# A change to a kernel

A Trainium2 kernel in raw Bass. Each change is traced through the code before it is run; then its result is given, and at the end why.

## The inputs

From the reference program:

~~~python
D_MODEL = 1024
BATCH = 1
SEQ = 512
DEPTH = 1
HEAD_DIM = 128
MIX_WIDTH = D_MODEL
GDN_WIDTH = MIX_WIDTH // 2
RET_WIDTH = MIX_WIDTH - GDN_WIDTH
GDN_HEADS = GDN_WIDTH // HEAD_DIM
RET_HEADS = RET_WIDTH // HEAD_DIM
SHORT_CONV = 4
FFN_CONV = 3
D_FF = ((8 * D_MODEL // 3 + 255) // 256) * 256
CHUNK = 64
RET_ROPE_BASE = 10000.0
EPS = 1e-6
IN_SPLITS = (GDN_WIDTH, GDN_WIDTH, GDN_WIDTH, GDN_WIDTH, GDN_HEADS, GDN_HEADS,
             RET_WIDTH, RET_WIDTH, RET_WIDTH, RET_WIDTH)
IN_COLS = 4 * GDN_WIDTH + 2 * GDN_HEADS + 4 * RET_WIDTH
DEPTH_2 = 2
HEAD_DIM_2 = 64
Q_HEADS = 8
KV_HEADS = 2
GROUP = Q_HEADS // KV_HEADS
ATTN_WIDTH = Q_HEADS * HEAD_DIM_2
KV_WIDTH = KV_HEADS * HEAD_DIM_2
WINDOW = 128
BLOCK = 128
POOL_WIDTH = D_MODEL - ATTN_WIDTH
POOL_WINDOWS = (2, 4, 8, 16)
POOL_GROUPS = len(POOL_WINDOWS)
POOL_GC = POOL_WIDTH // POOL_GROUPS
EVEN_IN = ATTN_WIDTH + 2 * KV_WIDTH + ATTN_WIDTH + POOL_WIDTH + POOL_WIDTH
CONV_WIDTH = D_MODEL
CONV_K = 31
def setup_inputs(seed=0):
    out = dict(first_inputs(seed))
    for name, value in second_inputs(seed + 1).items():
        if name != "x":
            out[name + "_2"] = value
    return out
def setup_inputs(seed=0):
    import zlib
    import numpy as np
    out = dict(_drawn_inputs(seed))
    spreads = {}
    factors = {'gdn_norm_w': 4.504, 'mlp_norm_w': 2.939, 'a_sinks_2': 3.802, 'c_ln_b_2': 4.766}
    for name, (base, spread) in spreads.items():
        noise = np.random.default_rng([zlib.crc32(name.encode()), seed]).standard_normal(out[name].shape)
        drawn = base * np.exp(spread * noise) if base else spread * noise
        out[name] = __import__('jax').numpy.asarray(drawn.astype(out[name].dtype))
    for name, factor in factors.items():
        out[name] = (out[name] * factor).astype(out[name].dtype)
    return out
~~~

## The kernel

This version passes the check below. Parts that the changes do not touch are left out, as marked.

~~~python
import math
from contextlib import ExitStack
import numpy as np
import concourse.bass as bass
from concourse import mybir
P = 128
S = 512
D = 1024
KT = D // P
NB = S // P
H = 4
GW = H * P
# ... lines 13 to 31 left out
MUL, ADD, SUB = ALU.mult, ALU.add, ALU.subtract
# ... lines 33 to 90 left out
def build(nc, a, const, out):
    ctx = ExitStack()
    with ctx:
        base = (nc.sbuf_base + 31) // 32 * 32
        def at(name, shape, dt, off):
            return nc.alloc_sbuf_tensor_at(name, shape, dt, offset=base + off)
        def sem(name):
            return ctx.enter_context(nc.semaphore(name))
        RAW = at("raw", [P, 2, KT, 256], F32, 0)
        WH = at("w_hi", [P, 4, 4, P], F32R, 16384)
        WL = at("w_lo", [P, 4, 4, P], F32R, 24576)
        XA = at("x_a", [P, KT, 2, S], F32R, 32768)
        AR = 65536
        G = 204800
        IDENT = at("ident", [P, P], F32, G)
        ONES = at("ones", [P, P], F32, G + 512)
        RSTD = at("rstd", [P, S], F32, G + 1024)
        ACC = at("acc", [P, S], F32, G + 3072)
        PAR = at("params", [P, NPAR], F32, G + 5120)
        VEC = PAR[:, 0:NVEC]
        GCW = PAR[:, 88:136].rearrange("p (i t) -> p i t", i=4)
        MCW = PAR[:, 136:268].rearrange("p (i t) -> p i t", i=3)
        DCW = PAR[:, 272:520].rearrange("p (i t) -> p i t", i=CK)
        RCOL = at("rstd_col", [P, NB], F32, G + 7200)
        CB = at("const_bias", [P, 4], F32, G + 7232)
        KQ = at("kq", [P, H, 2, S], F32, AR)
        V = at("v", [P, H, S], F32, AR + 16384)
        RV = at("ret_v", [P, H, NB, P], F32, AR + 24576)
        XT = at("x_t", [P, KT, S], F32, AR + 16384)
        GT = at("gates", [P, 8, S], F32, AR + 32768)
        M = at("m", [P, NB * H, P], F32, AR + 32768)
        T = at("t", [P, NB * H, P], F32, AR + 40960)
        TT = at("tt", [P, NB * H, P], F32, AR + 49152)
# ... lines 124 to 130 stand in the diff
        VB = at("vb", [P, H, P], F32, AR + 81920)
        KB = at("kb", [P, H, P], F32, AR + 83968)
        KD = at("kd", [P, H, P], F32, AR + 86016)
        NW = at("nw", [P, H, P], F32, AR + 88064)
        UU = at("uu", [P, H, P], F32, AR + 90112)
        QD = at("qd", [P, H, P], F32, AR + 92160)
        ST8 = at("state", [P, H, P], F32, AR + 94208)
        CS = at("cos_sin", [P, 2, S], F32, AR + 96256)
        DR = at("ret_decay", [P, H, S], F32, AR + 100352)
        RQ = at("rq", [P, 2, S], F32, AR + 108544)
        RK = at("rk", [P, 2, S], F32, AR + 112640)
        RS = at("ret_s", [P, 2, S], F32, AR + 116736)
        SC = at("scratch", [P, 4, S], F32, AR + 124960)
        MASK = at("masks", [P, 3 * P + 6 * 64], F32, AR + 133152)
        AB = at("ab", [16, S], F32, AR + 136224)
        ABR = at("ab_raw", [P, KT, 8], F32, AR + 138272)
        SM = at("small", [P, 12, 16], F32, G + 7264)
        ABW = at("ab_hi_lo", [P, KT, 16], F32R, AR + 116736)
        ABT = SM[:, 0:2, :].rearrange("p a b -> p (a b)").rearrange("p (c e) -> p c e", e=8)
        UPPER = MASK[:, 0:P]
        LOWER = MASK[:, P:2 * P]
        BLOCK = MASK[:, 2 * P:3 * P]
        EYEB = MASK[:, 3 * P:3 * P + BK]
        BLOCK32 = MASK[:, 3 * P + BK:3 * P + BK + 32]
        DQ = at("blocks_cut", [P, NB * H, 32], F32, AR + 73728)
        DH = at("blocks_half", [P, NB * H, 16], F32, AR + 73728 + 2048)
        DB = at("blocks", [P, NB * H, BK], F32, AR + 73728 + 3072)
        XD = at("blocks_inv", [P, NB * H, BK], F32, AR + 73728 + 4096)
        XS = at("row_spread", [P, NB * H, BK], F32, AR + 73728 + 5120)
        XP = at("row_product", [P, NB * H, BK], F32, AR + 73728 + 6144)
        GG = SM[:, 2, :]
# ... lines 162 to 216 left out
        PS = ctx.enter_context(nc.psum_tensor("ps", [P, 8, S], F32))
        MX = PS[:, 4:8, :]
        MEAN = CT[:, 0, :]
        RPOST = PS[:, 6, :]
        YT = (PS[:, 5, :], PS[:, 7, :])
        DSUM = SQ3[:, 0, :]
        SSUM = SQ3[:, 1, :]
        LOGVAR = LSQ[:, 0, :]
        OFFSUM = PS[:, 7, :]
        RLN = PS[:, 6, :]
        raw_in = [sem("raw_in0"), sem("raw_in1")]
        w_hi, w_lo = sem("w_hi_ready"), sem("w_lo_ready")
        half_done = sem("half_done")
        bank_free = sem("bank_free")
        op_src, op_hi, op_lo = sem("op_src"), sem("op_hi"), sem("op_lo")
        sq_ready, acc_done = sem("sq_ready"), sem("acc_done")
        sqw_ready, accw_done = sem("weighted_sq_ready"), sem("weighted_acc_done")
        pre0_mean, pre0_rstd = sem("pre0_mean_ready"), sem("pre0_rstd_ready")
        stat_filled, rstd_ready = sem("stat_filled"), sem("rstd_ready")
        dchain, achain, gchain = sem("dve_step"), sem("act_step"), sem("pool_step")
        x_in = [sem("x_in%d" % k) for k in range(KT)]
        first_in = [sem("first_weights_in0"), sem("first_weights_in1")]
        par_in, taps_in = sem("norm_weights_in"), sem("conv_taps_in")
        dr_in, out_done = sem("ret_decay_in"), sem("out_done")
        c2_in, x2_in, ali_in = sem("const2_in"), sem("x2_in"), sem("alibi_in")
        ident_in = sem("ident_in")
        head_in, head_hi, head_lo = sem("head_weights_in"), sem("head_hi_ready"), sem("head_lo_ready")
        ones_ready = sem("ones_ready")
        conv_ready, silu_done = sem("gdn_conv_ready"), sem("gdn_silu_done")
# ... lines 246 to 252 stand in the diff
        dmm_ready, dexp, dt_ready = sem("dmm_ready"), sem("decay_exp"), sem("dt_ready")
        g_filled, m_ready, qk_filled = sem("g_filled"), sem("m_ready"), sem("qk_filled")
        qkt_ready, t2_ready = sem("qkt_ready"), sem("t2_ready")
        blocks_cut = sem("blocks_cut")
        tt_filled, tt_ready = sem("tt_filled"), sem("tt_ready")
        xp_filled, xs_ready = sem("xp_filled"), sem("xs_ready")
        txp_filled, upd_done = sem("txp_filled"), sem("upd_done")
        t_filled, t_taken = sem("t_filled"), sem("t_taken")
        rot_ready = sem("ret_rotated")
        rs_filled, rs_ready = sem("ret_s_filled"), sem("ret_s_ready")
        ro_filled, ro_ready = sem("ret_o_filled"), sem("ret_o_ready")
        rsq_ready, rssq_filled, rr_ready = sem("ret_sq"), sem("ret_ssq_filled"), sem("ret_rstd")
        tok_filled, tokv_ready, tokk_ready = sem("tok_filled"), sem("tok_v_ready"), sem("tok_k_ready")
        nw_filled, nw_ready = sem("nw_filled"), sem("nw_ready")
        u_filled, u_ready = sem("u_filled"), sem("u_ready")
        qd_ready = sem("qd_ready")
        so_filled, o_ready, s_ready = sem("so_filled"), sem("gdn_o_ready"), sem("state_ready")
        gate_done, head_gated = sem("gate_silu"), sem("head_gated")
        ff_conv, ff_silu = sem("ff_conv"), sem("ff_silu")
        sc_filled, sc_ready, p_exp, p_ready = (sem("scores_filled"), sem("scores_max"),
                                               sem("probs_exp"), sem("probs_ready"))
        pt_filled, pt_ready = sem("pt_filled"), sem("pt_ready")
        ov_filled, ov_taken = sem("att_o_filled"), sem("att_o_taken")
        pool_ready, py_filled, py_taken = sem("pooled_ready"), sem("pool_y_filled"), sem("pool_y_taken")
        ff_prod, ff_hi, ff_lo = sem("ff_product"), sem("ff_hi"), sem("ff_lo")
        sig_done = sem("sigmoid_done")
        tap_rounded, tap_parts = sem("tap_hi_ready"), sem("tap_parts_ready")
        tapw_ready, glu_ready = sem("tap_weights_ready"), sem("glu_ready")
        g_hi, g_lo = sem("glu_hi_ready"), sem("glu_lo_ready")
# ... lines 282 to 293 left out
        def f32(ap):
            return ap.bitcast(F32)
# ... lines 296 to 299 left out
        def _(sp):
# ... lines 301 to 331 left out
            sp.dma_start(ALD[:, 0:4], a["gdn_a_log"][0].rearrange("(a n) -> a n", a=1)
                         .broadcast_to([P, 4])).then_inc(c2_in, 16)
            sp.dma_start(ALD[:, 4:8], a["gdn_dt_bias"][0].rearrange("(a n) -> a n", a=1)
                         .broadcast_to([P, 4])).then_inc(c2_in, 16)
# ... lines 336 to 370 left out
            for p in range(U5 // 2, U6 // 2):
# ... lines 372 to 381 left out
                if j == 1:
# ... lines 383 to 387 left out
                    sp.dma_start(SINK[:, :], a["a_sinks_2"][0].rearrange("(a n) -> a n", a=1)
                                 .broadcast_to([P, QH])).then_inc(ali_in, 16)
# ... lines 390 to 399 left out
            for p in range(U7 // 2, U7 // 2 + 8):
# ... lines 401 to 406 left out
                if j == 2:
                    sp.wait_ge(op_src, 32)
                    sp.dma_start(WPOST[:, :], a["post_norm_2"][1:2, :].broadcast_to([P, D])) \
# ... lines 410 to 446 left out
        def _(gp):
            def split_lo(n, later=0):
                gp.wait_ge(w_hi, later + n + 1)
                nc.gpsimd.tensor_tensor(ring_half(WL, n), raw_half(n), f32(ring_half(WH, n)), SUB) \
# ... lines 451 to 454 left out
            nc.gpsimd.memset(ONES[:, :], 1.0).then_inc(ones_ready, 1)
# ... lines 456 to 458 left out
            for k, hi, lo in ((0, head_hi, head_lo), (2, w_hi, w_lo)):
                for n in range(2):
                    gp.wait_ge(hi, n + 1)
                    nc.gpsimd.tensor_tensor(WL[:, n, k:k + 2, :], RAW[:, 0, k:k + 2, n * P:(n + 1) * P],
                                            f32(WH[:, n, k:k + 2, :]), SUB).then_inc(lo, 1)
# ... lines 464 to 467 left out
            nc.gpsimd.tensor_tensor(LB[:, :, :], LOWER.unsqueeze(1).broadcast_to([P, 16, P]),
                                    BETA.unsqueeze(2).broadcast_to([P, 16, P]), MUL).then_inc(lb_ready, 1)
# ... lines 470 to 479 left out
            def tap_parts_made():
# ... lines 481 to 491 left out
                nc.gpsimd.tensor_tensor(DCWL[:, 1:32, :], DCW[:, :, :], f32(DCWH[:, 1:32, :]), SUB) \
                    .then_inc(tap_parts, 1)
                gp.wait_ge(tap_parts, 9)
            def tap_weights(k, parts=(0, 1)):
# ... lines 496 to 502 left out
                for part in parts:
                    taps = (DCWH, DCWL)[part]
                    w = TW0[:, part, :, :] if k == 0 else TW[:, k % 4, part, :, :]
                    nc.gpsimd.tensor_tensor(w.rearrange("p j (q c) -> p (j q) c", c=32),
                                            EYE32[:, :].unsqueeze(1).broadcast_to([P, 32, 32]),
                                            f32(taps[:, :, k]).unsqueeze(2).broadcast_to([P, 32, 32]), MUL) \
# ... lines 509 to 520 left out
        def _(act):
# ... lines 522 to 526 left out
            def step(ins):
                steps[0] += 1
                ins.then_inc(achain, 1)
                act.wait_ge(achain, steps[0])
            def split_hi(n, i=None):
# ... lines 532 to 536 left out
                elif i is None:
# ... lines 538 to 542 left out
                nc.scalar.activation(ring_half(WH, n), raw_half(n), ACT.Copy).then_inc(w_hi, 1)
# ... lines 544 to 552 left out
            def operand_hi(src, dst, scale):
                nc.scalar.activation(dst, src, ACT.Copy, scale=scale).then_inc(op_hi, 1)
            def square(st, k, src, dst):
                if k >= 2:
                    act.wait_ge(acc_done, squares_before(st) + k - 1)
                nc.scalar.activation(dst, src, ACT.Square).then_inc(sq_ready, 1)
# ... lines 559 to 580 left out
            for n in range(2):
                nc.scalar.activation(WH[:, n, 0:2, :], RAW[:, 0, 0:2, n * P:(n + 1) * P], ACT.Copy) \
# ... lines 583 to 586 left out
            for n in range(2):
                nc.scalar.activation(WH[:, n, 2:4, :], RAW[:, 0, 2:4, n * P:(n + 1) * P], ACT.Copy) \
# ... lines 589 to 606 left out
            def tile_silu(u):
                act.wait_ge(conv_ready, u + 1)
                d = KQ[:, u % 4, u // 4, :] if u < 8 else V[:, u - 8, :]
                nc.scalar.activation(d, d, ACT.Silu).then_inc(silu_done, 1)
            def values(c):
                act.wait_ge(tok_filled, 2 * c + 2)
                for h in range(H):
                    nc.scalar.activation(VB[:, h, :], PS[:, 5, h * P:(h + 1) * P], ACT.Copy,
                                         scale=BETA[:, 4 * c + h:4 * c + h + 1]).then_inc(tokv_ready, 1)
            def new_values(c):
                act.wait_ge(u_filled, c + 1)
                nc.scalar.activation(UU[:, :, :], PS[:, 7, :].rearrange("p (h v) -> p h v", h=H), ACT.Copy) \
                    .then_inc(u_ready, 1)
            def outputs(c):
                act.wait_ge(so_filled, 2 * c + 1)
                nc.scalar.activation(KQ[:, :, 1, c * P:(c + 1) * P],
                                     PS[:, 6, :].rearrange("p (h i) -> p h i", h=H), ACT.Copy) \
                    .then_inc(o_ready, 1)
            def weights_t(c):
                act.wait_ge(nw_filled, c)
                nc.scalar.activation(NW[:, :, :], PS[:, 6, :].rearrange("p (h c) -> p h c", h=H), ACT.Copy) \
                    .then_inc(nw_ready, 1)
            def inverse_columns(l):
                s = 1 << l
                for c in range(NB):
                    act.wait_ge(t_filled, 4 * (l - FIRST_LEVEL - 1) + c + 1)
                    t_, ps = (x.rearrange("p h (b two s) -> p h b two s", two=2, s=s)[:, :, :, 0, :]
                              for x in (T[:, 4 * c:4 * c + 4, :],
                                        PS[:, 4 + c, :].rearrange("p (h i) -> p h i", h=H)))
                    nc.scalar.activation(t_, ps, ACT.Copy).then_inc(t_taken, 1)
            def ret_out(h):
                act.wait_ge(ro_filled, h + 1)
                nc.scalar.activation(RV[:, h, :, :].rearrange("p b i -> p (b i)"), PS[:, 6, :], ACT.Copy) \
                    .then_inc(ro_ready, 1)
            def ret_norm(r):
                table(LN_EXP_SET)
                act.wait_ge(rssq_filled, r + 1)
                rr = RR[:, 2 * r:2 * r + 2, :]
                step(nc.scalar.activation(rr, MX[:, 0:2, :], ACT.Ln, bias=CB[:, 0:1], scale=1.0 / P))
                nc.scalar.activation(rr, rr, ACT.Exp, scale=-0.5).then_inc(rr_ready, 1)
            def ret_operand(h):
                act.wait_ge(op_src, h + 1)
                operand_hi(RV[:, h, :, :].rearrange("p b i -> p (b i)"), XA[:, h, 0, :], 1.0)
            for u in range(U1, U2):
                if u == 15:
                    split_hi(34)
                else:
# ... lines 654 to 662 stand in the diff
                    act.wait_ge(sp_in, 1)
                    step(nc.scalar.activation(SPM, SPM, ACT.Exp))
                    step(nc.scalar.activation(SPM, SPM, ACT.Ln, bias=CB[:, 2:3]))
                    step(nc.scalar.activation(ALD[:, 0:4], ALD[:, 0:4], ACT.Exp))
                    nc.scalar.activation(SPB, SPB, ACT.Exp, scale=-1.0).then_inc(sp_done, 1)
# ... lines 668 to 674 stand in the diff
                    step(nc.scalar.activation(R4[:, :, :], MX, ACT.Ln, bias=CB[:, 0:1]))
                    nc.scalar.activation(R4[:, :, :], R4[:, :, :], ACT.Exp, scale=-0.5, bias=CB[:, 1:2]) \
                        .then_inc(r4_ready, 1)
                if u == 14:
                    act.wait_ge(gc_ready, 1)
                    nc.scalar.activation(EGC, GC, ACT.Exp).then_inc(eb_ready, 1)
                    act.wait_ge(gcb_filled, 1)
                    nc.scalar.activation(EB[:, :, :].rearrange("p a i -> p (a i)"),
                                         MX.rearrange("p b s -> p (b s)"), ACT.Exp).then_inc(eb_ready, 1)
                    split_hi(33)
                    act.wait_ge(dmm_ready, 1)
                    nc.scalar.activation(T[:, :, :], T[:, :, :], ACT.Exp).then_inc(dexp, 1)
                    act.wait_ge(dmm_ready, 2)
                    nc.scalar.activation(M[:, :, :], M[:, :, :], ACT.Exp, scale=-1.0).then_inc(dexp, 1)
                if u == 16:
                    act.wait_ge(c2_in, 80)
                    act.wait_ge(m_ready, 1)
                    for r in range(0, P, 32):
                        nc.scalar.activation(DQ[r:r + 32, :, :], M[r:r + 32, :, r:r + 32], ACT.Copy) \
                            .then_inc(blocks_cut, 1)
                    nc.scalar.activation(XD[:, :, :], EYEB.unsqueeze(1).broadcast_to([P, 16, BK]), ACT.Copy) \
                        .then_inc(blocks_cut, 1)
                if u in LEVEL_AT and u > T_AT:
                    inverse_columns(LEVEL_AT[u])
                if u in RET_GAP:
                    ret_out(RET_GAP.index(u))
                if u == T_AT - 1:
                    act.wait_ge(tt_filled, 1)
                    nc.scalar.activation(TT[:, :, :].rearrange("p a i -> p (a i)"),
                                         MX.rearrange("p b s -> p (b s)"), ACT.Copy).then_inc(tt_ready, 1)
                if u == 24:
                    values(0)
                if u == 25:
                    act.wait_ge(ro_ready, 4)
                    nc.scalar.activation(RR[:, :, :], RV[:, :, :, :].rearrange("p h b i -> p h (b i)"),
                                         ACT.Square).then_inc(rsq_ready, 1)
# ... lines 711 to 730 left out
                if u == 31:
# ... lines 732 to 741 left out
                    for h in range(H):
                        nc.scalar.activation(RR[:, h, :], KQ[:, h, 1, :], ACT.Square).then_inc(rsq_ready, 1)
# ... lines 744 to 752 left out
            def head_operand(h):
                act.wait_ge(op_src, 4 + h + 1)
                operand_hi(KQ[:, h, 1, :], XA[:, 4 + h, 0, :], 1.0)
# ... lines 756 to 780 left out
            def gate_and_product(j, n):
# ... lines 782 to 784 left out
                else:
                    act.wait_ge(ff_prod, n + (j - 1))
                    nc.scalar.activation(ACTS[:, bass.ds(n + (j - 2), 1), 0, :]
                                         .rearrange("p a s -> p (a s)"), PRODF[:, j - 2, :], ACT.Copy) \
# ... lines 789 to 802 left out
            def from_down(k):
# ... lines 804 to 808 left out
                nc.scalar.activation(SQW[:, k % 2, :], RES[:, k, :], ACT.Square, scale=vec("final_norm_w", k)) \
# ... lines 810 to 840 left out
            for u in range(U5, U6):
# ... lines 842 to 850 left out
                if j == 0:
                    act.wait_ge(vt_filled, 1)
                    nc.scalar.activation(VS[:, :, :], PS[:, 7, :].rearrange("p (b d) -> p b d", b=NB),
                                         ACT.Copy).then_inc(vt_ready, 1)
                if 2 <= j <= 9:
                    act.wait_ge(pt_filled, j - 1)
                    lo = 1 if j - 2 < 2 else 0
                    nc.scalar.activation(PTS[:, :, lo:2, :],
                                         PS[:, 6:8, :].rearrange("p b (t w i) -> p (b t) w i", t=2, w=2)
                                         [:, :, lo:2, :], ACT.Copy).then_inc(pt_ready, 1)
                if 1 <= j <= 8:
                    probs(j - 1)
                if 2 <= j <= 9:
                    b, tp = (j - 2) // 2, (j - 2) % 2
                    act.wait_ge(ov_filled, j - 1)
                    nc.scalar.activation(MIXF[:, 2 * tp:2 * tp + 2, b * P:(b + 1) * P],
                                         PS[:, 6, 0:256].rearrange("p (t i) -> p t i", t=2),
                                         ACT.Copy).then_inc(ov_taken, 1)
                if j >= 0:
                    split_second(u)
                if j == 9:
                    act.wait_ge(py_filled, 1)
                    for g in range(4):
                        nc.scalar.activation(PL[:, g, :], MX[:, g, :], ACT.Copy,
# ... lines 875 to 894 left out
            for u in range(U6, U7):
                splits(u)
                k = u - U6
                if k == 1:
                    nc.scalar.activation(DCWH[:, 1:32, :], DCW[:, :, :], ACT.Copy).then_inc(tap_rounded, 1)
# ... lines 900 to 908 left out
            for k in range(KT):
# ... lines 910 to 916 left out
                nc.scalar.activation(SQ5[:, k, :], RES[:, k, :], ACT.Square).then_inc(sq_ready, 1)
            def gated(k):
# ... lines 919 to 925 left out
                nc.scalar.activation(GH[:, k % 2, HEAD:], GLU[:, k % 2, :], ACT.Copy).then_inc(g_hi, 1)
# ... lines 927 to 929 left out
            def last_phase(k):
                act.wait_ge(cv_filled, k + 1)
                for r in range(4):
                    nc.scalar.activation(CV[32 * r:32 * r + 32, k, :], PS[96:128, 4 + r, :], ACT.Copy) \
                        .then_inc(cv_copied, 1)
            def ln_square(k):
# ... lines 936 to 938 left out
                nc.scalar.activation(LSQ[:, k % 2, :], CV[:, k, :], ACT.Square).then_inc(lsq_ready, 1)
# ... lines 940 to 978 left out
            def x_by_token(k):
                act.wait_ge(rest_filled, k + 1)
                nc.scalar.activation(REST[:, :, k * P:(k + 1) * P],
                                     PS[:, REST_BANK[k], :].rearrange("p (b f) -> p b f", b=NB),
                                     ACT.Copy).then_inc(rest_taken, 1)
# ... lines 984 to 992 left out
            def square_by_token(g, b):
# ... lines 994 to 999 left out
                nc.scalar.activation(CT[:, b % 2, :], PS[:, (M8 + b) % 4, :], ACT.Square,
# ... lines 1001 to 1021 left out
        def _(dve):
# ... lines 1023 to 1025 left out
            def step(ins):
                steps[0] += 1
                ins.then_inc(dchain, 1)
                dve.wait_ge(dchain, steps[0] if late[0] is None else late[0] + steps[0])
            def tile_done(u):
                dve.wait_ge(half_done, halves_when_done(u))
            def operand_lo(f, src, dst_lo, dst_hi, scale=1.0):
                dve.wait_ge(op_hi, f + 1)
                v.scalar_tensor_tensor(out=dst_lo, in0=src, scalar=scale, in1=f32(dst_hi), op0=MUL, op1=SUB) \
# ... lines 1035 to 1044 left out
            def lastdim(ap):
                return ap.unsqueeze(2).broadcast_to([P, 16, P])
# ... lines 1047 to 1063 left out
            def conv_tile(u):
                t = {0: 4, 1: 0, 2: 8}[u // 4] + u % 4
                d = KQ[:, u % 4, u // 4, :] if u < 8 else V[:, u - 8, :]
# ... lines 1067 to 1093 left out
            def level(l):
# ... lines 1095 to 1104 left out
                mask = MASK[0:i1, 3 * P + 64 * l:3 * P + 64 * (l + 1)].rearrange("p (b s) -> p b s", s=s) \
                    .unsqueeze(1).broadcast_to([i1, H, 64 // s, s])
# ... lines 1107 to 1109 left out
                for c in range(NB):
                    dve.wait_ge(txp_filled, n + c + 1)
                    u_ = half(TT[0:i1, 4 * c:4 * c + 4, :], 1)
                    v.tensor_tensor(u_, u_, part(4 + c, 256), SUB).then_inc(upd_done, 1)
            def level_by_halves(l):
                s = 2 << l
                n = 4 * (l - FIRST_LEVEL)
                mask = MASK[:, 3 * P + 64 * l:3 * P + 64 * l + 32].unsqueeze(1).broadcast_to([P, H, 32])
# ... lines 1118 to 1121 left out
                for c in range(NB):
                    dve.wait_ge(txp_filled, n + c + 1)
                    for r in (slice(0, 64), slice(64, P)):
                        u_ = TT[r, 4 * c:4 * c + 4, r].rearrange("p h (b two s) -> p h b two s", two=2, s=s) \
                            [:, :, :, 1, :]
                        ins = v.tensor_tensor(u_, u_, PS[r, 4 + c, 256:256 + P]
                                              .rearrange("p (h b s) -> p h b s", h=H, s=s), SUB)
                    ins.then_inc(upd_done, 1)
            def by_block(ap):
                return ap.rearrange("p (b c) -> p b c", c=BK).unsqueeze(1).broadcast_to([P, 16, P // BK, BK])
            def cut_blocks():
                dve.wait_ge(blocks_cut, 4)
                step(v.tensor_tensor(DQ[:, :, :], DQ[:, :, :], BLOCK32.unsqueeze(1).broadcast_to([P, 16, 32]), MUL))
# ... lines 1135 to 1137 left out
                step(v.tensor_tensor(XD[:, :, 0:1], XD[:, :, 0:1], DB[:, :, 0:1], SUB))
            def eliminate(k):
# ... lines 1140 to 1143 left out
                step(v.tensor_tensor(XP[:, :, 0:w], XS[:, :, 0:w],
                                     DB[:, :, k:k + 1].broadcast_to([P, 16, w]), MUL))
                step(v.tensor_tensor(XD[:, :, 0:w], XD[:, :, 0:w], XP[:, :, 0:w], SUB))
# ... lines 1147 to 1154 left out
            def keys(c):
                kt = PS[:, 4, :].rearrange("p (h d) -> p h d", h=H)
                dve.wait_ge(tok_filled, 2 * c + 1)
                if c > 0:
                    step(v.tensor_tensor(KB[:, :, :], kt, BEN[:, 4 * c:4 * c + 4].unsqueeze(2)
                                         .broadcast_to([P, H, P]), MUL))
                    state(c - 1)
                v.tensor_tensor(KD[:, :, :], kt, KDC[:, 4 * c:4 * c + 4].unsqueeze(2)
                                .broadcast_to([P, H, P]), MUL).then_inc(tokk_ready, 1)
                if c > 0:
                    v.tensor_tensor(QD[:, :, :], KQ[:, :, 1, c * P:(c + 1) * P],
                                    EB[:, 4 * c:4 * c + 4, :], MUL).then_inc(qd_ready, 1)
            def state(c):
                dve.wait_ge(so_filled, 2 * c + 2)
                for h in range(H):
                    ps = PS[:, 7, h * P:(h + 1) * P]
                    if c == 0:
                        ins = v.tensor_copy(ST8[:, h, :], ps)
                    else:
                        ins = v.scalar_tensor_tensor(out=ST8[:, h, :], in0=ST8[:, h, :],
                                                     scalar=EB[:, 4 * c + h, P - 1:P], in1=ps,
                                                     op0=MUL, op1=ADD)
                ins.then_inc(s_ready, 1)
            for u in range(U1, U2):
                if u == 4:
                    dve.wait_ge(ab_filled, 1)
                    v.tensor_tensor(AB[:, :], PS[0:16, 7, :], RSTD[0:16, :], MUL).then_inc(ab_rows, 1)
                if u == 8:
                    dve.wait_ge(abt_filled, 1)
                    abt = PS[:, 7, 0:64].rearrange("p (c two e) -> p c two e", two=2, e=8)
                    step(v.tensor_copy(ABT, abt[:, :, 0, :]))
                    step(v.tensor_tensor(ABT, ABT, abt[:, :, 1, :], ADD))
                    v.tensor_copy(RCOL[:, :], PS[:, 6, 0:NB]).then_inc(rcol_ready, 1)
                    spm, spr, spb = (x.rearrange("p (c h) -> p c h", h=H) for x in (SPM, SPR, SPB))
                    step(v.tensor_tensor(spr, ABT[:, :, 0:4],
                                         ALD[:, 4:8].unsqueeze(1).broadcast_to([P, NB, H]), ADD))
# ... lines 1191 to 1196 stand in the diff
                    spr = SPR.rearrange("p (c h) -> p c h", h=H)
                    step(v.tensor_tensor(SPR, SPR, SPM, ADD))
                    step(v.scalar_tensor_tensor(out=gg, in0=spr, scalar=-1.0,
                                                in1=ALD[:, 0:4].unsqueeze(1).broadcast_to([P, NB, H]),
# ... lines 1201 to 1208 stand in the diff
                    dve.wait_ge(gc_filled, 1)
                    v.tensor_copy(GC, PS[:, 4, 0:16]).then_inc(gc_ready, 1)
                    v.tensor_tensor(CS[:, 0, :], CS[:, 0, :], RSTD[:, :], MUL)
                    step(v.tensor_tensor(CS[:, 1, :], CS[:, 1, :], RSTD[:, :], MUL))
                    dve.wait_ge(r4_ready, 2)
                    v.tensor_tensor(KQ[:, :, 1, :], KQ[:, :, 1, :], R4[:, :, :], MUL).then_inc(kq_normed, 1)
                if u == 14:
                    dve.wait_ge(eb_ready, 1)
                    step(v.scalar_tensor_tensor(out=BEN, in0=BETA, scalar=-1.0, in1=EGC, op0=MUL, op1=MUL))
                    dve.wait_ge(eb_ready, 2)
                    v.tensor_tensor(TT[:, :, :], MX16, lastdim(GC), SUB).then_inc(x1_ready, 1)
                    dve.wait_ge(x1_ready, 1)
                    v.tensor_scalar(T[:, :, :], TT[:, :, :], 0.0, None, ALU.min).then_inc(dmm_ready, 1)
                    v.tensor_scalar(M[:, :, :], TT[:, :, :], 0.0, None, ALU.max).then_inc(dmm_ready, 1)
                if u == 16:
                    dve.wait_ge(m_ready, 1)
                    tile_done(16)
                    rotate_first(16)
                    cut_blocks()
                    for k in range(1, BK - 1):
                        eliminate(k)
                    v.tensor_tensor(T[:, :, :], T[:, :, :], UPPER.unsqueeze(1).broadcast_to([P, 16, P]), MUL) \
                        .then_inc(dt_ready, 1)
                    dve.wait_ge(dt_ready, 1)
                    v.tensor_copy(KDC.unsqueeze(2), T[:, :, P - 1:P])
                    dve.wait_ge(qk_filled, 1)
                    v.tensor_tensor(QKT[:, :, :], MX16, T[:, :, :], MUL).then_inc(qkt_ready, 1)
                    dve.wait_ge(qkt_ready, 1)
                    v.tensor_tensor(T[:, :, :].rearrange("p a (b c) -> p a b c", c=BK),
                                    XD[:, :, :].unsqueeze(2).broadcast_to([P, 16, P // BK, BK]),
# ... lines 1239 to 1275 left out
                if u == 1:
# ... lines 1277 to 1279 left out
                    v.tensor_tensor(ABW[:, :, 8:16], ABR[:, :, :], f32(ABW[:, :, 0:8]), SUB).then_inc(ab_split, 1)
# ... lines 1281 to 1289 left out
            for h in range(H):
                dve.wait_ge(rsq_ready, 1 + h + 1)
                o = KQ[:, h, 1, :]
                v.scalar_tensor_tensor(out=o, in0=o, scalar=vec("gdn_norm_w"), in1=GT[:, 4 + h, :],
                                       op0=MUL, op1=MUL).then_inc(head_gated, 1)
            for h in range(H + 1):
                if h < H:
                    dve.wait_ge(rr_ready, 2 + h + 1)
                    dve.wait_ge(head_gated, h + 1)
                    o = KQ[:, h, 1, :]
                    v.tensor_tensor(o, o, RR[:, h, :], MUL).then_inc(op_src, 1)
                if h >= 1:
                    operand_lo(12 + h - 1, KQ[:, h - 1, 1, :], XA[:, 3 + h, 1, :], XA[:, 3 + h, 0, :])
# ... lines 1303 to 1318 left out
            with dve.Fori(0, 11) as i:
# ... lines 1320 to 1339 left out
                for j in range(2):
# ... lines 1341 to 1343 left out
                    v.tensor_tensor(act_lo, PRODF[:, j, :], f32(act_hi), SUB).then_inc(ff_lo, 1)
# ... lines 1345 to 1369 left out
            def scores(j):
# ... lines 1371 to 1380 left out
                step(v.tensor_tensor(AS[:, 3, 0:4], sink, AS[:, 0, 0:4], SUB))
                v.tensor_scalar(AS[:, 1, 0:4], AS[:, 0, 0:4], -1.0, None, MUL).then_inc(sc_ready, 1)
            def normalize(j):
# ... lines 1384 to 1388 left out
                v.tensor_tensor(sb, sb, AS[:, 4, 0:4].unsqueeze(2).broadcast_to([P, 4, 256 - lo]), MUL) \
                    .then_inc(p_ready, 1)
            def pool(g):
# ... lines 1392 to 1397 left out
                step(v.scalar_tensor_tensor(out=PL[:, g, :], in0=src[:, 16:], scalar=0.5 ** (g + 1),
                                            in1=UPD[:, 0, 16:], op0=MUL, op1=SUB))
                step(v.tensor_tensor(src[:, 16:32], src[:, 16:32], ITAB[:, g, :], MUL))
                v.tensor_tensor(PL[:, g, 0:16], src[:, 16:32], UPD[:, 0, 16:32], SUB).then_inc(pool_ready, 1)
# ... lines 1402 to 1476 left out
            def glu(k):
# ... lines 1478 to 1489 left out
                v.tensor_tensor(GL[:, k % 2, HEAD:], GLU[:, k % 2, :], f32(GH[:, k % 2, HEAD:]), SUB) \
# ... lines 1491 to 1507 left out
            def center(k):
                dve.wait_ge(dchain, steps[0])
                dve.wait_ge(cv_ready, k + 1)
                v.scalar_tensor_tensor(out=CV[:, k, :], in0=CV[:, k, :], scalar=vec("dw_b", k), in1=MEAN,
                                       op0=ADD, op1=SUB).then_inc(centered, 1)
# ... lines 1513 to 1524 left out
            def ln_statistics():
# ... lines 1526 to 1529 left out
                step(v.scalar_tensor_tensor(out=ACC[:, :], in0=PS[:, 6, :], scalar=1.0 / D, in1=ACC[:, :],
                                            op0=MUL, op1=SUB))
# ... lines 1532 to 1623 left out
        def _(pe):
# ... lines 1625 to 1632 left out
            def half_unit(n, out, X, k0, kn, first, last, fill=None, later=None, midst=None):
                for s_ in (w_hi, w_lo):
                    pe.wait_ge(s_, n + 1 if later is None else later + (n + 1))
                for k in range(kn):
                    if k == 2 and midst is not None:
                        midst()
                    if fill is not None:
# ... lines 1640 to 1644 left out
            def deltanet_ssq():
# ... lines 1646 to 1648 left out
                for h in range(H):
                    pe.wait_ge(rsq_ready, 1 + h + 1)
                    mm(PS[:, 4 + h, :], ONES[:, :], RR[:, h, :], start=True, stop=True).then_inc(rssq_filled, 1)
# ... lines 1652 to 1671 left out
            def two_units(q, m, X, k0, j0, fill=None, midway=None):
                for k in range(4):
                    if k == 0 and midway is not None:
                        stat(midway)
                    if fill is not None:
# ... lines 1677 to 1691 left out
            def unit(u, m, X, fill=None, later=None, mlater=None, midway=None, between=None, third=None):
# ... lines 1693 to 1722 left out
                if m >= 4:
                    pe.wait_ge(bank_free, m - 3 if mlater is None else mlater + (m - 3))
                out = PS[:, m % 4, :]
                half_unit(2 * u, out, X, 0, 4, True, False, fill, later)
                if between is not None:
                    between()
                half_unit(2 * u + 1, out, X, 4, 4, False, True, fill, later, third)
            def wide_half(n, X, fill=None, last_of=None):
# ... lines 1731 to 1735 left out
                if fill is not None:
                    operand(8 * fill + k)
                w, wl = (r[:, n % 4, :, :].rearrange("p t c -> p (t c)") for r in (WH, WL))
                for b in range(NB):
# ... lines 1740 to 1743 left out
                    if k == KT - 1 and b < NB - 1 and last_of is not None:
# ... lines 1745 to 1760 left out
            def stat(st):
                pe.wait_ge(acc_done, squares_before(st) + 8)
                mm(PS[:, 7, :], ONES[:, :], ACC[:, :], start=True, stop=True).then_inc(stat_filled, 1)
            def attention_stat():
                pe.wait_ge(acc_done, squares_before(4) + 7)
                mm(PS[:, 7, :], ONES[:, :], ACC[:, :], start=True, stop=False)
                pe.wait_ge(sq_ready, squares_before(5))
                mm(PS[:, 7, :], ONES[:, :], SQ3[:, 1, :], start=False, stop=True).then_inc(stat_filled, 1)
            def pre1_stat():
                pe.wait_ge(sq_ready, squares_before(5) + 8)
                mm(PS[:, 7, :], ONES[:, :], SQ5[:, KT - 2, :], start=True, stop=False)
                mm(PS[:, 7, :], ONES[:, :], SQ5[:, KT - 1, :], start=False, stop=False)
                pe.wait_ge(acc5_ready, 1)
                mm(PS[:, 7, :], ONES[:, :], ACC[:, :], start=False, stop=True).then_inc(stat_filled, 1)
            def final_stats():
                stat(2)
                pe.wait_ge(accw_done, KT)
                mm(PS[:, 6, :], ONES[:, :], ACCW[:, :], start=True, stop=True).then_inc(stat_filled, 1)
            def rstd_columns(n):
                pe.wait_ge(rstd_ready, n)
                for b in range(NB):
                    ins = mm(PS[:, 6, b:b + 1], RSTD[0:1, b * P:(b + 1) * P], ONES[0:1, 0:1],
# ... lines 1783 to 1785 left out
            for _ in range(16):
                mm(PS[:, 7, 0:P], ONES[:, :], ONES[:, :], start=True, stop=True)
# ... lines 1788 to 1815 left out
            def t_transposes():
# ... lines 1817 to 1822 left out
                for a_ in range(16):
                    ins = tr(PS[:, 4 + a_ // 4, (a_ % 4) * P:(a_ % 4 + 1) * P], T[:, a_, :], IDENT[:, :])
                ins.then_inc(tt_filled, 1)
            def level(l):
# ... lines 1827 to 1853 left out
                for c in range(NB):
                    pe.wait_ge(xs_ready, n + c + 1)
                    for h in range(H):
                        a_ = 4 * c + h
                        if l == 5:
                            ins = mm(PS[0:64, 4 + c, 256 + h * 64:256 + (h + 1) * 64], T[0:64, a_, 0:64],
                                     half(XZ[0:64, c, h, :], 1), start=True, stop=True)
                        else:
                            for r in halves:
                                ins = mm(PS[r, 4 + c, 256 + h * 32:256 + (h + 1) * 32], T[r, a_, r],
                                         XZ[r, c, h, 0:32], start=True, stop=True)
                    ins.then_inc(txp_filled, 1)
            def by_token(c):
# ... lines 1867 to 1869 left out
                for j, bank in ((0, 4), (1, 5)):
                    for h in range(H):
                        src = KQ[:, h, 0, c * P:(c + 1) * P] if j == 0 else V[:, h, c * P:(c + 1) * P]
# ... lines 1873 to 1910 left out
            def ret_ssq(r):
# ... lines 1912 to 1914 left out
                for h in range(2):
                    ins = mm(PS[:, 4 + h, :], ONES[:, :], RR[:, 2 * r + h, :], start=True, stop=True)
                ins.then_inc(rssq_filled, 1)
            for u in range(U1, U2):
                if 12 <= u < 16:
                    wide_half(2 * u, XA)
                    wide_half(2 * u + 1, XA)
                elif u == T_AT:
                    unit(u, u, XA, between=t_transposes)
                elif u == 26:
                    unit(u, u, XA, between=lambda: new_values(0))
                elif u == 31:
                    unit(u, u, XA, between=lambda: weights_t(3), third=lambda: new_values(3))
                else:
                    unit(u, u, XA, fill=0 if u == 0 else None, midway=0)
                if u == 5:
                    pe.wait_ge(ab_split, 2)
                    pe.wait_ge(rstd_ready, 1)
                    for k in range(KT):
                        if k > 0:
                            mm(PS[0:8, 7, :], ABW[:, k, 0:8], XA[:, k, 1, :], start=False, stop=False)
                        ins = mm(PS[0:16, 7, :], ABW[:, k, :], XA[:, k, 0, :], start=k == 0, stop=k == KT - 1)
                        if k == 0:
                            mm(PS[0:8, 7, :], ABW[:, k, 0:8], XA[:, k, 1, :], start=False, stop=False)
                    ins.then_inc(ab_filled, 1)
                if u == 7:
                    pe.wait_ge(ab_rows, 1)
                    pe.wait_ge(ident_in, 16)
                    rstd_columns(1)
                    for c in range(NB):
                        ins = tr(PS[:, 7, 16 * c:16 * c + 16], AB[:, c * P:(c + 1) * P], IDENT[0:16, 0:16])
# ... lines 1946 to 1968 stand in the diff
                        pe.wait_ge(x1_ready, 1)
                        pe.wait_ge(kq_normed, 2)
                    else:
                        pe.wait_ge(m_ready, 1)
                    for c in range(NB):
                        for h in range(H):
                            ins = mm(PS[:, 4 + c, h * P:(h + 1) * P], KQ[:, h, 0, c * P:(c + 1) * P],
                                     KQ[:, h, u - 15, c * P:(c + 1) * P], start=True, stop=True)
                    ins.then_inc(g_filled if u == 15 else qk_filled, 1)
                if u in LEVEL_AT:
                    heads = sum(g < u for g in RET_GAP)
                    if heads:
                        pe.wait_ge(ro_ready, heads)
                        pe.wait_ge(rs_ready, 4 * heads)
                    level(LEVEL_AT[u])
                if u in RET_GAP:
                    pe.wait_ge(qkt_ready, 1)
                    ret_head(RET_GAP.index(u))
                if u == 24:
                    pe.wait_ge(rs_ready, 16)
                    pe.wait_ge(upd_done, 16)
                    by_token(0)
                if u == 25:
                    ret_ssq(0)
                if u == 26:
                    pe.wait_ge(rr_ready, 1)
                    by_token(1)
                    out_and_state(0)
                if u == 27:
# ... lines 1998 to 2099 left out
            for _ in range(22):
                mm(PS[:, 4, 0:P], ONES[:, :], ONES[:, :], start=True, stop=True)
            def conv_part(k):
# ... lines 2103 to 2109 left out
                for j in range(TAP_STEPS):
                    for part, g in ((0, GH), (0, GL), (1, GH)):
                        for r in range(4):
                            p = slice(32 * r, 32 * r + 32)
                            first, last = j == 0 and part == 0 and g is GH, j == TAP_STEPS - 1 and part == 1
# ... lines 2115 to 2118 left out
            def shift_mean():
                pe.wait_ge(bank_free, M7 + SHIFT_AFTER + 1 - 3)
                pe.wait_ge(shift_sum, 1)
                mm(PS[:, (M7 + SHIFT_AFTER + 1) % 4, :], ONES[:, :], ACC[:, :], start=True, stop=True) \
                    .then_inc(shift_filled, 1)
            def ln_sums():
                pe.wait_ge(cv_ready, KT)
                pe.wait_ge(dsum_ready, 1)
                mm(PS[:, 7, :], ONES[:, :], DSUM, start=True, stop=True).then_inc(lnsum_filled, 1)
                pe.wait_ge(lsq_added, KT - 1)
                mm(PS[:, 6, :], ONES[:, :], SSUM, start=True, stop=True).then_inc(lnsum_filled, 1)
# ... lines 2130 to 2158 left out
def constants():
# ... lines 2160 to 2181 left out
    return {
# ... lines 2183 to 2187 left out
        "inv_cnt": np.broadcast_to((1.0 / cnt).astype(f)[None], (P, 4, 16)).copy(),
# ... lines 2189 to 2191 left out
def by_partition(x):
    return x.reshape(-1, P).T
def laid_out(inputs):
    x = {name: np.ascontiguousarray(inputs[name]) for name in _AS_GIVEN}
    x["a_sinks_2"] = np.ascontiguousarray(x["a_sinks_2"][:, SCORE_ORDER])
    x["x"] = np.ascontiguousarray(inputs["x"][0].T.reshape(KT, P, S).transpose(1, 0, 2))
# ... lines 2198 to 2225 left out
~~~

## The check

Each version is built for the chip and then run in the instruction-level simulator with its race detector on. The run must end, and the outputs must be finite and agree with the reference within bounds. A version can fail by a data race, a semaphore race, a deadlock, NaN or inf, wrong values, a read of memory that it has not written, or a refusal by the build. The simulator fills memory that was never written with NaN and refuses most reads of bytes that still belong to an earlier tile. The race detector takes semaphore waits and drains, with what follows from them, as order. Queue order serves between TensorE's matmuls and transposes, except in the row-tile case below; on another engine it does not order a compute instruction's write after an earlier compute instruction's read, whatever the distance. It also counts as data races, when nothing orders them, two engines on one PSUM bank and 32-partition quadrant, reads included; two matmuls from different row tiles of one tiling mode into one bank and quadrant; and two Pool instructions in which different Q7 cores both read or both write the same 16 partitions, the cores being counted from each operand's start partition. A wait on an engine's compute instruction covers its earlier compute instructions. Most reads of SBUF or PSUM bytes last written under another tensor's name are refused, padding included.

## Change 1, to the kernel above

~~~diff
--- before.py
+++ after.py
@@ -124,7 +124,15 @@
         QKT = at("qkt", [P, NB * H, P], F32, AR + 57344)
         R4 = at("r4", [P, H, S], F32, AR + 57344)
         EB = at("eb", [P, NB * H, P], F32, AR + 65536)
-        SQ4 = at("sq4", [P, H, S], F32, AR + 65536)
+        KSQ = at("key_squares", [P, H, S], F32, AR + 65536)
+        QSQ = at("query_squares", [P, H, S], F32, AR + 49152)
+        SQH = (at("key_squares_hi", [P, H, S], F32R, AR + 32768), at("query_squares_hi", [P, H, S], F32R, AR + 124960))
+        SQL = (at("key_squares_lo", [P, H, S], F32R, AR + 108544), at("query_squares_lo", [P, H, S], F32R, AR + 65536))
+        GUH = at("decay_upper_hi", [P, NB * H, P], F32R, AR + 40960)
+        GUL = at("decay_upper_lo", [P, NB * H, P], F32R, AR + 49152)
+        GGH = at("decay_hi", [P, 16], F32R, AR + 136224)
+        GGL = at("decay_lo", [P, 16], F32, AR + 136224 + 64)
+        ONESR = at("ones_r", [P, P], F32R, AR + 136224 + 128)
         XZ = at("xz", [P, NB, H, P], F32, AR + 73728)
         LB = at("lb", [P, NB * H, P], F32, AR + 73728)
         RR = at("rr", [P, H, S], F32, AR + 73728)
@@ -246,7 +254,8 @@
         ab_split, ab_filled, ab_rows = sem("ab_split"), sem("ab_filled"), sem("ab_rows")
         abt_filled, abt_ready, rcol_ready = sem("abt_filled"), sem("abt_ready"), sem("rcol_ready")
         sp_in, sp_done, gb_ready = sem("softplus_in"), sem("softplus_exp"), sem("g_beta_ready")
-        sqk, ssq_filled, r4_ready = sem("kq_squares"), sem("kq_ssq_filled"), sem("kq_norm_ready")
+        sqk, ssq_filled, r4_ready = sem("kq_squares_hi"), sem("kq_ssq_filled"), sem("kq_norm_ready")
+        sqk_lo = sem("kq_squares_lo")
         kq_normed, gu_ready = sem("kq_normed"), sem("gu_ready")
         gc_filled, gc_ready, lb_ready = sem("gc_filled"), sem("gc_ready"), sem("lb_ready")
         gcb_filled, eb_ready, x1_ready = sem("gcb_filled"), sem("eb_ready"), sem("x1_ready")
@@ -654,9 +663,14 @@
                     splits(u)
                 for i in SILU_AT.get(u, ()):
                     tile_silu(i)
-                if u == 6:
-                    act.wait_ge(silu_done, 4)
-                    nc.scalar.activation(SQ4[:, :, :], KQ[:, :, 0, :], ACT.Square).then_inc(sqk, 1)
+                if u == 6 or u == 10:
+                    act.wait_ge(silu_done, u - 2)
+                    q = (u - 6) // 4
+                    nc.scalar.activation((KSQ, QSQ)[q][:, :, :], KQ[:, :, q, :], ACT.Square).then_inc(sqk, 1)
+                if u == 7 or u == 11:
+                    q = (u - 7) // 4
+                    act.wait_ge(sqk, 2 * q + 1)
+                    nc.scalar.activation(SQH[q][:, :, :], (KSQ, QSQ)[q][:, :, :], ACT.Copy).then_inc(sqk, 1)
                 if u == 12:
                     act.wait_ge(silu_done, 8)
                     table(LN_EXP_SET)
@@ -668,7 +682,6 @@
                     act.wait_ge(ssq_filled, 1)
                     step(nc.scalar.activation(R4[:, :, :], MX, ACT.Ln, bias=CB[:, 0:1]))
                     nc.scalar.activation(R4[:, :, :], R4[:, :, :], ACT.Exp, scale=-0.5).then_inc(r4_ready, 1)
-                    nc.scalar.activation(SQ4[:, :, :], KQ[:, :, 1, :], ACT.Square).then_inc(sqk, 1)
                 if u == 13:
                     act.wait_ge(ssq_filled, 2)
                     act.wait_ge(kq_normed, 1)
@@ -1191,6 +1204,13 @@
                     step(v.scalar_tensor_tensor(out=SPM, in0=SPR, scalar=-1.0, in1=SPR, op0=MUL, op1=ALU.min))
                     step(v.tensor_scalar(SPR, SPR, 0.0, None, ALU.max))
                     v.tensor_copy(spb, ABT[:, :, 4:8]).then_inc(sp_in, 1)
+                if u == 9 or u == 12:
+                    q = (u - 9) // 3
+                    if q == 0:
+                        v.tensor_copy(ONESR[:, :], ONES[:, :]).then_inc(sqk_lo, 1)
+                    dve.wait_ge(sqk, 2 * q + 2)
+                    v.tensor_tensor(SQL[q][:, :, :], (KSQ, QSQ)[q][:, :, :], f32(SQH[q][:, :, :]), SUB) \
+                        .then_inc(sqk_lo, 1)
                 if u == 12:
                     dve.wait_ge(sp_done, 1)
                     gg = GG.rearrange("p (c h) -> p c h", h=H)
@@ -1201,8 +1221,12 @@
                                                 op0=MUL, op1=MUL))
                     step(v.tensor_scalar(SPB, SPB, 1.0, None, ADD))
                     v.reciprocal(BETA, SPB).then_inc(gb_ready, 1)
-                    v.tensor_tensor(T[:, :, :], UPPER.unsqueeze(1).broadcast_to([P, 16, P]), lastdim(GG), MUL) \
-                        .then_inc(gu_ready, 1)
+                    step(v.tensor_copy(GGH[:, :], GG))
+                    step(v.tensor_tensor(GGL[:, :], GG, f32(GGH[:, :]), SUB))
+                    dve.wait_ge(sqk_lo, 3)
+                    for gu, g in ((GUH, f32(GGH[:, :])), (GUL, GGL[:, :])):
+                        v.tensor_tensor(gu[:, :, :], UPPER.unsqueeze(1).broadcast_to([P, 16, P]), lastdim(g), MUL) \
+                            .then_inc(gu_ready, 1)
                     dve.wait_ge(r4_ready, 1)
                     v.tensor_tensor(KQ[:, :, 0, :], KQ[:, :, 0, :], R4[:, :, :], MUL).then_inc(kq_normed, 1)
                 if u == 13:
@@ -1946,23 +1970,27 @@
                     ins.then_inc(abt_filled, 1)
                 if u == 12 or u == 13:
                     pe.wait_ge(conv_ready, 12)
-                    pe.wait_ge(sqk, u - 11)
+                    pe.wait_ge(sqk, 2 * (u - 11))
+                    pe.wait_ge(sqk_lo, u - 10)
                     pe.wait_ge(sp_in, 1)
                     pe.wait_ge(rcol_ready, 1)
                     if u == 13:
                         pe.wait_ge(r4_ready, 1)
-                        pe.wait_ge(gu_ready, 1)
+                        pe.wait_ge(gu_ready, 2)
                         mm(PS[:, 4, 0:16], UPPER, GG, start=True, stop=True).then_inc(gc_filled, 1)
                     for h in (1, 2, 3, 0):
                         if h == 0 and u == 13:
                             pe.wait_ge(gc_ready, 1)
-                        ins = mm(PS[:, 4 + h, :], ONES[:, :], SQ4[:, h, :], start=True, stop=True)
+                        mm(PS[:, 4 + h, :], ONESR[:, :], SQH[u - 12][:, h, :], start=True, stop=False)
+                        ins = mm(PS[:, 4 + h, :], ONESR[:, :], SQL[u - 12][:, h, :], start=False, stop=True)
                     ins.then_inc(ssq_filled, 1)
                 if u == 14:
                     pe.wait_ge(r4_ready, 2)
                     for c in range(NB):
-                        ins = mm(PS[:, 4 + c, :], ONES[:, :],
-                                 T[:, 4 * c:4 * c + 4, :].rearrange("p h i -> p (h i)"), start=True, stop=True)
+                        for gu in (GUH, GUL):
+                            ins = mm(PS[:, 4 + c, :], ONESR[:, :],
+                                     gu[:, 4 * c:4 * c + 4, :].rearrange("p h i -> p (h i)"),
+                                     start=gu is GUH, stop=gu is GUL)
                     ins.then_inc(gcb_filled, 1)
                 if u == 15 or u == 16:
                     if u == 15:
~~~

### Trace

1. The hunks, in order.
   - Names: `SQ4` goes. `KSQ` (AR+65536), `QSQ` (49152), `SQH` (32768 and 124960), `SQL` (108544 and 65536), `GUH` (40960), `GUL` (49152), `GGH`, `GGL` and `ONESR` (from 136224) come.
   - Semaphores: `sqk_lo` is added, and the variable `sqk` keeps its name while its semaphore becomes `kq_squares_hi`.
   - ScalarE: squares at u=6 and 10, roundings at u=7 and 11; the Square at u=12 goes.
   - VectorE: `ONESR` and `SQL[0]` at u=9, `SQL[1]` at u=12; `GGH`, `GGL`, `GUH`, `GUL` replace the upper-triangle product in `T`.
   - TensorE: u=12 and 13 use two matmuls per bank, u=14 likewise; the counts waited for change.

2. Extents. A [P,4,S] or [P,16,P] fp32 tile is 8192 bytes. `SQH[0]` is 32768..40960 (over `M`), `GUH` 40960..49152 (over `T`), `QSQ` and `GUL` 49152..57344 (over `TT`), and `R4` starts at 57344. `KSQ` and `SQL[1]` are 65536..73728 (over `EB`). `SQL[0]` is 108544..116736 (`RQ`, `RK`), ending where `ABW` begins. `SQH[1]` is 124960..133152, exactly `SC`, ending at `MASK`. `GGH` takes 64 bytes, `GGL` the next 64, `ONESR` 136352..136864, inside `AB`, which ends at 138272. No tile reaches a live neighbour by extent.

3. `sqk` counts: ScalarE alone increments, 1 at u=6, 2 at u=7, 3 at u=10, 4 at u=11. ScalarE waits `2*q+1`, so 1 and 3, before each rounding. VectorE waits 2 and 4; TensorE waits `2*(u-11)`, 2 and 4. `sqk_lo`: VectorE alone, 1 for `ONESR`, 2 for `SQL[0]`, 3 for `SQL[1]`. TensorE waits `u-10`, 2 then 3. Every threshold has one set of producers, from one engine.

4. Does the earlier query square stall on its own queue? `act.wait_ge(silu_done, u - 2)` needs 4 at u=6 and 8 at u=10. Tiles 4 to 7 are `KQ[:, :, 1, :]`, the correct data. Whether tile 7's Silu is issued by u=10 depends on `SILU_AT`, which is left out. No printed line shows a stall.

5. Can VectorE's new wait close a cycle? At u=12 it waits for `sqk` 4, from ScalarE's u=11. The following block already waits for `sp_done`, which ScalarE issues in its u=12 trip, later in its program, so the wait is weaker than an existing one. At u=9 it needs ScalarE's u=7, two trips earlier. TensorE's `sqk_lo` waits stand after unit 12 and 13, and need VectorE's u=9 and the opening of its u=12. VectorE's `r4_ready` 1 comes after `SQL[1]` and needs only TensorE's u=12 sums, which ask for `sqk_lo` 2. This closes for the printed waits.

6. Is `AB` still being read when `ONESR` is written at u=9? TensorE's transposes of `AB` end in `abt_filled`, for which VectorE waits at u=8. `GGH` and `GGL` follow at u=12. `ONES` is Pool's memset; VectorE has already passed `ab_filled` and the RSTD results made with it.

7. `SQL[1]` overwrites `KSQ`. ScalarE's read of `KSQ` at u=7 is covered by `sqk` 4. VectorE's own read at u=9 needs more than queue order: the check does not order a write after an earlier read there. A wait on a later VectorE instruction covers it. Such `step` waits belong to the chained work of tiles between u=9 and u=12, but `conv_tile`'s body is left out; nothing printed shows the lack of one.

8. `GUL` overwrites `QSQ`. ScalarE's copy is covered by `sqk` 4, and VectorE's subtraction by `dve.wait_ge(sqk_lo, 3)`, printed just ahead of the loop. That subtraction is the instruction which makes 3. The wait does close the hazard.

9. `GGH` is written inside `step`, and `GGL` reads it afterwards; `GGL` too is stepped before `GUL`. `GG` itself is stepped in the preceding instruction. The Trainium skill's Vector engine page says the pipeline drain does not make a same-engine read-after-write safe; these semaphore waits do.

10. Later owners of the borrowed bytes. `R4` is filled after `ssq_filled`, so VectorE's `r4_ready` 1 and 2 cover TensorE's reads of `SQH` and `SQL`. `M` at u=14 follows; `EB` on ScalarE at u=14 follows its own wait for `ssq_filled` 2. `TT` is written after `eb_ready` 2, which follows ScalarE's `gcb_filled`, so the reads of `GUL` and `GUH` have ended before `TT` and `T` land. The rotation at u=16 may use `SC`, `RQ`, `RK` after all this. Each is rewritten under its own name before the printed reads of it.

11. Earlier owners. Is `SC` a convolution temporary on VectorE while ScalarE writes `SQH[1]` at u=11? The body of `conv_tile` is left out, as would be any uses of `RQ` and `RK` before u=9. This remains unseen, not shown to fail.

12. Operands. TensorE receives F32R on both sides: `ONESR` with `SQH`, `SQL`, `GUH`, `GUL`. All five are written as F32R by ScalarE or VectorE, so rounded by their producer, as `WH` and `XA` are. `GGL` stays F32, and is read only by VectorE. `UPPER` with `GG` stays fp32 on both sides. All start partitions are 0.

13. PSUM. At u=12, h=1,2,3,0 gives banks 5,6,7,4, each with start True then False. The PSUM page says a first matmul clears its whole bank and the next accumulates; both write the same 512 columns. At u=13 bank 4 first holds `GC`, and h=0 waits for `gc_ready`. At u=14 `start=gu is GUH` and `stop=gu is GUL` give the same pair per bank. Bank 7's earlier reader is covered by `sp_in`, bank 6's by `rcol_ready`; between u=12 and u=13 the reader is covered by `r4_ready` 1.

14. Values. High plus low restores each square to near fp32, and ones are exact in F32R. The upper mask is 0 or 1, so `GUH` holds `GGH` exactly; `GUL` rounds only a small remainder. `TT` subtracts `GC`, made by an fp32 matmul; the mismatch is near fp32 rounding. Nothing coarse enters.

15. Forecast: no certain fault emerges. The riskiest printed access is `GUL` over `QSQ`, closed by `dve.wait_ge(sqk_lo, 3)`. What remains is the unseen use of `SC` and the unseen `SILU_AT`. A pass is expected.

Verdict before the run: it passes the check (chance of passing: 77 in 100).

### Result

The version passed the check. It also gave the right result on a Trainium2 chip.

## Why change 1 passed

A near version read memory that it had not written, or went out of bounds:

~~~text
RuntimeError: Attempt to read data for sbuf tensor ones_r_81 (id: 38) accessed memory that's potentially conflicting with
  - ones_54 (line 96, 
~~~

From that version to this one:

~~~diff
--- before.py
+++ after.py
@@ -133,5 +133,5 @@
         GGH = at("decay_hi", [P, 16], F32R, AR + 136224)
         GGL = at("decay_lo", [P, 16], F32, AR + 136224 + 64)
-        ONESR = at("ones_r", [P, P], F32R, G + 512)
+        ONESR = at("ones_r", [P, P], F32R, AR + 136224 + 128)
         XZ = at("xz", [P, NB, H, P], F32, AR + 73728)
         LB = at("lb", [P, NB * H, P], F32, AR + 73728)
@@ -1207,4 +1207,6 @@
                 if u == 9 or u == 12:
                     q = (u - 9) // 3
+                    if q == 0:
+                        v.tensor_copy(ONESR[:, :], ONES[:, :]).then_inc(sqk_lo, 1)
                     dve.wait_ge(sqk, 2 * q + 2)
                     v.tensor_tensor(SQL[q][:, :, :], (KSQ, QSQ)[q][:, :, :], f32(SQH[q][:, :, :]), SUB) \
@@ -1222,5 +1224,5 @@
                     step(v.tensor_copy(GGH[:, :], GG))
                     step(v.tensor_tensor(GGL[:, :], GG, f32(GGH[:, :]), SUB))
-                    dve.wait_ge(sqk_lo, 2)
+                    dve.wait_ge(sqk_lo, 3)
                     for gu, g in ((GUH, f32(GGH[:, :])), (GUL, GGL[:, :])):
                         v.tensor_tensor(gu[:, :, :], UPPER.unsqueeze(1).broadcast_to([P, 16, P]), lastdim(g), MUL) \
@@ -1970,5 +1972,5 @@
                     pe.wait_ge(conv_ready, 12)
                     pe.wait_ge(sqk, 2 * (u - 11))
-                    pe.wait_ge(sqk_lo, u - 11)
+                    pe.wait_ge(sqk_lo, u - 10)
                     pe.wait_ge(sp_in, 1)
                     pe.wait_ge(rcol_ready, 1)
~~~

The place most easily broken is the F32R tile of ones, `ONESR`, of shape `[P, P]`. TensorE reads `ONESR[:, :]` in the sums at u=12, 13 and 14. The bytes must have been written under the name `ones_r`, because the check refuses most reads of bytes last written under another tensor's name, this one included.

The near version declared `ONESR` at `G + 512`, the very offset of `ONES`, and had no write to it. Pool's `nc.gpsimd.memset(ONES[:, :], 1.0)` wrote those bytes under the name `ones`. The message names this pair: a read of `ones_r_81` potentially conflicting with `ones_54`. The rule comes from the check and the message. The bytes themselves would have held 1.0.

This version puts `ONESR` at `AR + 136224 + 128` and fills it with `v.tensor_copy(ONESR[:, :], ONES[:, :]).then_inc(sqk_lo, 1)`. The copy makes `sqk_lo` 1, `SQL[0]` 2 and `SQL[1]` 3. TensorE's `pe.wait_ge(sqk_lo, u - 10)` therefore asks for 2 at u=12, which covers the copy and `SQL[0]`, and for 3 at u=13.

The new place lies inside `AB`. VectorE passes `abt_filled` at u=8, after the transposes that read `AB`, and only then writes `ONESR` at u=9. `dve.wait_ge(sqk_lo, 3)` also keeps `GUL` off `QSQ` until `SQL[1]` has been made.

The trace in hindsight. Step 6, with the counts of step 3 and the producers listed in step 12, decided it: `ONESR` gets its own write, after the last read of `AB`, and the wait covers it.

Step 13 says of bank 7 "earlier reader is covered by `sp_in`". This holds: the `ABT` reads of `PS[:, 7, 0:64]` are stepped before `sp_in`. Step 9 misplaces one detail: `GG` is not stepped in the instruction just before the `GGH` copy. The step on `gg` comes earlier, with the `SPB` addition and `v.reciprocal(BETA, SPB)` between them; its wait still orders the read, so the conclusion holds. Step 13 is loose in one phrase: by the PSUM page the first matmul clears the written-bits of its bank, not the data, which changes nothing here because both matmuls write the same 512 columns.

Steps 4, 7 and 11 rested on left-out lines: `SILU_AT`, the body of `conv_tile`, and the users of `SC`, `RQ` and `RK`. The pass settles for the check that no deadlock, race or misread arises there. The separate chip run gave the right result.

To carry over. When a change adds a second tensor name for data that already exists, check that the bytes are written under the new name before the first read, and that the reader's wait count includes that write.
